# A change to a kernel

A Trainium2 kernel in raw Bass. Each change is traced through the code before it is run; then its result is given, and at the end why.

## The inputs

From the reference program:

~~~python
D_MODEL = 1024
BATCH = 1
SEQ = 512
DEPTH = 1
GRID_W = 64
CTX_LEN = 256
HEAD_DIM = 64
ATT_W = D_MODEL // 2
NA_HEADS = ATT_W // HEAD_DIM
NA_ROWS_MAX = 8
NA_COLS = 16
NA_QCOLS = 16
SG_W = D_MODEL // 4
SG_GROUPS = 4
SG_CHUNK = 128
CV_W = D_MODEL // 4
CV_GROUPS = 4
CV_KERNEL = 31
MIX_W = ATT_W + SG_W + CV_W
N_IN = 3 * ATT_W + 2 * SG_W + 2 * CV_W
D_FF = 256 * ((8 * D_MODEL // 3 + 255) // 256)
FFN_KERNEL = 3
EPS = 1e-6
NEG_INF = -1e30
ATT_HEADS = 8
ATT_WIDTH = ATT_HEADS * HEAD_DIM
CONV_GROUPS = 8
CONV_WIDTH = D_MODEL - ATT_WIDTH
CONV_K = 3
FFN_CONV_K = 3
D_FF_2 = 2816
Q_BLOCK = 128
RMS_EPS = 1e-6
IN_COLS = 3 * ATT_WIDTH + 3 * CONV_WIDTH + 2 * D_MODEL
IN_SPLITS = (ATT_WIDTH, 2 * ATT_WIDTH, 3 * ATT_WIDTH,
             3 * ATT_WIDTH + CONV_WIDTH, 3 * ATT_WIDTH + 2 * CONV_WIDTH,
             3 * ATT_WIDTH + 3 * CONV_WIDTH, 3 * ATT_WIDTH + 3 * CONV_WIDTH + D_MODEL)
_drawn_inputs = setup_inputs
def setup_inputs(seed=0):
    out = dict(first_inputs(seed))
    for name, value in second_inputs(seed + 1).items():
        if name != "x":
            out[name + "_2"] = value
    return out
def setup_inputs(seed=0):
    import zlib
    import numpy as np
    out = dict(_drawn_inputs(seed))
    spreads = {}
    factors = {'norm1_g': 2.992,
     'na_rpb': 4.91,
     'sg_norm_g': 6.116,
     'sg_norm_b': 8.0,
     'sg_b': 3.152,
     'cv_b': 8.0,
     'cv_norm_g': 18.297,
     'cv_norm_b': 40.027,
     'ffn_conv_b': 21.477,
     'norm2_g': 6.006}
    for name, (base, spread) in spreads.items():
        noise = np.random.default_rng([zlib.crc32(name.encode()), seed]).standard_normal(out[name].shape)
        drawn = base * np.exp(spread * noise) if base else spread * noise
        out[name] = __import__('jax').numpy.asarray(drawn.astype(out[name].dtype))
    for name, factor in factors.items():
        out[name] = (out[name] * factor).astype(out[name].dtype)
    return out
~~~

## The kernel

This version passes the check below. Parts that the changes do not touch are left out, as marked.

~~~python
from contextlib import ExitStack
import numpy as np
import concourse.bass as bass
from concourse import mybir
from concourse.alu_op_type import AluOpType as ALU
F32 = mybir.dt.float32
F32R = mybir.dt.float32r
ACT = mybir.ActivationFunctionType
AX = mybir.AxisListType
P = 128
D = 1024
KC = D // P
T = 512
TT = T // P
# ... lines 15 to 18 left out
ATT = HEADS * HD
AC = ATT // P
# ... lines 21 to 27 left out
FC = DFF // P
GRID_W = 64
ROWS = T // GRID_W
WIN = 16
SPAN = 32
GROUP = 8
CBLK = GRID_W // WIN
SPAN_START = [min(max(WIN * b - WIN // 2, 0), GRID_W - SPAN) for b in range(CBLK)]
SPAN_OFFS = sorted({SPAN_START[b] - WIN * b for b in range(CBLK)}, reverse=True)
SCALE = HD ** -0.5
EPS = 1e-6
NEG = -1e30
SLOT = 1024
# ... lines 41 to 53 left out
CONST_SIZES = [
    ("identity", P), ("group_mean", P), ("minus_ones", P), ("minus_tri", P), ("causal_neg", P),
# ... lines 56 to 58 left out
_at = 0
for _name, _n in CONST_SIZES:
    CONSTS[_name] = (_at, _n)
# ... lines 62 to 67 stand in the diff
OUT_ORDER = [0, 1, 4, 5, 6, 7, 2, 3]
OUT_SPLIT = 5
UP_TURN = 4
EARLY_SLOTS = (0, 1, 2, 3, 4, 5, 0, 1, 2, 3, 0, 1)
ADA_TILES = 8
EARLY_ROWS = KC
ROWS_BEFORE_NORM2 = 3 * KC
BETWEEN = [step for c in range(AC) for step in (("conv", c, 0), ("conv", c, 1), ("gate", 2 * c), ("conv", c, 2), ("gate", 2 * c + 1))]
# ... lines 76 to 79 left out
        self.io, self.load, self.tile_load, self.where, self.first, self.n_rows = io, [], [], [], {}, EARLY_ROWS
# ... lines 81 to 90 left out
        at = 0
# ... lines 92 to 114 left out
    l.tile("last", io["w_out_last"][:, :], OUT_SPLIT * P, 0, OUT_SPLIT)
# ... lines 116 to 147 left out
    fill, turn = [], [0]
# ... lines 149 to 178 left out
    total, done, order, at = sum(w for w, _ in fill), 0.0, [step for _, step in first_of_all], 0
# ... lines 180 to 196 left out
    pairs = AC * CBLK
# ... lines 198 to 209 left out
    order, at = [("between", 0)], 1
# ... lines 211 to 222 left out
def two_blocks(nc, io, out):
    with ExitStack() as whole:
        def sb(stack, name, shape, dt=F32):
            return stack.enter_context(nc.sbuf_tensor(name, shape, dt))
        def semaphore(name):
            return whole.enter_context(nc.semaphore(name))
        x = sb(whole, "x_res", [P, KC, T])
        h_hi = sb(whole, "h_hi", [P, KC, T], F32R)
        h_lo = sb(whole, "h_lo", [P, KC, T], F32R)
        cols = sb(whole, "cols_sb", [P, N_COLUMNS])
        consts = sb(whole, "consts_sb", [P, N_CONSTS])
        ones = sb(whole, "ones", [P, 1])
        mod = sb(whole, "mod", [P, 6 * KC])
        gain = sb(whole, "gain", [P, KC])
        squares = sb(whole, "squares", [P, 2, T])
# ... lines 238 to 243 stand in the diff
        raw = sb(whole, "raw_w", [P, RAW, SLOT])
        w_hi = sb(whole, "w_hi", [P, KEPT, SLOT], F32R)
        w_lo = sb(whole, "w_lo", [P, KEPT, SLOT], F32R)
        silu_c = sb(whole, "silu_c", [P, KC, 2])
        banks = whole.enter_context(nc.psum_tensor("banks", [P, 8, T], F32))
        bank = [banks[:, b, :] for b in range(8)]
        score_banks, turned_banks = banks[:, 0:2, :], banks[:, 2:4, :]
        with ExitStack() as modulated:
            silu_row = sb(modulated, "silu_row", [P, D])
# ... lines 253 to 285 left out
        with ExitStack() as branch:
# ... lines 287 to 291 left out
            with ExitStack() as stick:
# ... lines 293 to 297 left out
                with ExitStack() as undivided:
                    sp = sb(undivided, "sp", [P, STICK, T])
                sp_lo = sb(stick, "sp_lo", [P, STICK, T], F32R)
                minus = sb(stick, "minus", [P, 4 * P], F32R)
            with ExitStack() as merge:
# ... lines 303 to 309 stand in the diff
            y2_buf = sb(ffn2, "y2_buf", [P, KC, T])
        def col(name, i=0):
            at = COLUMNS[name][0] + i
            return cols[:, at:at + 1]
# ... lines 314 to 319 left out
        identity = const("identity")
# ... lines 321 to 325 left out
        sums, means, square_sums, stds, sg_factors = (stats[:, n * TT:(n + 1) * TT] for n in range(5))
        probs, probs_t = (squares, normed), (exact, probs_more)
        ada_sums = cv_scratch[:, :, 0:2 * P]
        factor, factor_ctx = cv_acc[:, 0, :], sg_square[:, :]
# ... lines 330 to 335 left out
            return a.rearrange("p (r g c) -> p r g c", r=ROWS, c=GROUP)
        low, high = slice(0, P // 2), slice(P // 2, P)
# ... lines 338 to 343 stand in the diff
            semaphore(f"in_{n}") for n in ("c", "cols", "consts", "crow", "xc", "sg_small", "vmid", "out"))
        s_bias = [semaphore(f"in_bias{i}") for i in range(2)]
        s_early = [semaphore(f"in_early{i}") for i in range(6)]
        s_x = [semaphore(f"in_x{i}") for i in range(KC // 2)]
        s_raw = [semaphore(f"in_raw{i}") for i in range(RAW)]
        s_hi = semaphore("tile_hi")
        s_lo = semaphore("tile_ready")
        s_used = semaphore("tile_used")
        s_cleared, s_modulation, s_ada_sums, s_selected = (semaphore(n) for n in ("cleared", "ada_tile", "ada_sums", "ada_selected"))
        s_row = semaphore("ada_row")
        s_ones, s_pads, s_silu_c, s_silu_row = (semaphore(n) for n in ("ones", "pads", "silu_c", "silu_row"))
        s_own = semaphore("vector_own")
        s_own_act = semaphore("scalar_own")
        class Count:
            def __init__(self, sem, base):
                self.sem, self.base = sem, base
            def at(self, n):
                return self.sem, self.base + n
            def chunk(self, k):
                return self.base + k + 1
        NORM_COUNTS = {"square": KC, "add": KC - 2, "sum": 1, "root": 1, "factor": 1, "spread": 1}
        norm_sems = [[semaphore(f"norm{i}_{n}") for n in NORM_COUNTS] for i in range(2)]
        norm_base = [[0] * len(NORM_COUNTS) for _ in range(2)]
        class NormSems:
            def __init__(self, at, **others):
                self.square, self.add, self.sum, self.root, self.factor, self.spread = (
                    Count(*of) for of in zip(norm_sems[at], norm_base[at]))
                for i, (n, counted) in enumerate(NORM_COUNTS.items()):
                    norm_base[at][i] += others.get(n, counted)
                self.bank, self.at = NORM_BANKS[at], at * TT
# ... lines 374 to 380 stand in the diff
            def __init__(self, plain, exact, both):
                self.plain, self.exact, self.hi, self.lo = (
                    Count(sem, KC * stages) for sem, stages in zip(input_sems, (plain, exact, both, both)))
        h_one, h_two, h_three, h_four = (InputSems(*n) for n in ((0, 0, 0), (0, 1, 1), (2, 1, 3), (4, 1, 5)))
        h_ctx = InputSems(0, 0, 0)
        h_ctx.plain, h_ctx.exact, h_ctx.hi, h_ctx.lo = (Count(semaphore(f"context_{n}"), 0) for n in ("plain", "exact", "hi", "lo"))
        s_factor, s_factor_ctx, s_xn, s_mods, s_gains, s_mod = (
            semaphore(n) for n in ("factor", "factor_ctx", "x_normed", "mods", "gains", "mod"))
        s_cv_gate, s_cv_in, s_tap_v = (semaphore(n) for n in ("cv_gate", "cv_in", "tap_v"))
        s_gelu_v, s_gelu_u, s_sg_turned, s_sg_copied, s_sg_centred, s_sg_root, s_sg_ready, s_sg_mixed, s_sg_done = (
            semaphore(n) for n in ("gelu_v", "gelu_u", "sg_turned", "sg_copied", "sg_centred", "sg_root", "sg_ready",
                                   "sg_mixed", "sg_done"))
        s_k_sum, s_k, s_v_sum, s_v, s_q = (semaphore(n) for n in ("k_sum", "k", "v_sum", "v", "q"))
        s_scores, s_max, s_exp, s_recip, s_probs, s_over, s_copied, s_values = (
            semaphore(n) for n in ("scores", "max", "exp", "recip", "probs", "over", "copied", "values"))
        s_gmean, s_gsquare, s_gcentred, s_groot, s_gfactor, s_gspread, s_gnorm, s_cv_out = (
            semaphore(n) for n in ("g_mean", "g_square", "g_centred", "g_root", "g_factor", "g_spread", "g_norm", "cv_out"))
        s_att, s_mix_hi, s_mix_lo, s_x1, s_late = (semaphore(n) for n in ("att", "mix_hi", "mix_lo", "x1", "late_out"))
# ... lines 399 to 404 stand in the diff
        s_cc, s_ccx, s_cc_centre, s_ccb, s_cnv_hi, s_cnv_lo, s_att_hi, s_att_lo = (
# ... lines 406 to 425 stand in the diff
        def stick_columns(n, j, t=None):
            b, at = stick_place(n, j)
            return b, slice(at + ((j if t is None else t) - j) * P, at + (TT - j) * P)
        VALUES_BANK, BETWEEN_BANKS = STICK, NORM_BANKS
        HALF = T // 2
        HALVES = [slice(0, HALF), slice(HALF, T)]
        NT = TT // 2
        FINAL_ORDER = (OUT_SPLIT, *range(OUT_SPLIT))
        ADA_BANKS = (4, 5, 4, NORM_BANKS[0])
        LATE_BANKS = (1, 2, 3, 4, 5)
        LAST_TWO = (OUT_SPLIT + 1, OUT_SPLIT + 2)
        TAP_PRODUCTS = 124
        PAIRS = [(c, b) for c in range(AC) for b in range(CBLK)]
        def last_two_bank(n, half):
            return 2 * half + n
# ... lines 441 to 446 stand in the diff
        def tensor_program(e):
            freed = {}
            def free(b):
                if b in freed:
                    e.wait_ge(*freed[b])
            def product(dst, lhs_hi, lhs_lo, rhs_hi, rhs_lo, first, last):
                e.matmul(dst, lhs_hi, rhs_lo, start=first, stop=False)
                e.matmul(dst, lhs_lo, rhs_hi, start=False, stop=False)
# ... lines 455 to 461 stand in the diff
                    hi, lo = tile_of(t + i)
                    for j in range(count):
                        k, w = k0 + j, slice(j * P, (j + 1) * P)
                        if i == 0 and j == 0:
                            free(b)
                        if ready is not None:
                            e.wait_ge(ready, need(k) if need else k + 1)
                        done = product(bank[b][:, :], hi[:, w], lo[:, w], src_hi[:, k, :], src_lo[:, k, :],
# ... lines 470 to 476 left out
            def side_by_side(t, banks, src_hi, src_lo, ready, need=None):
                parts = [tile_of(t + i) for i in range(2)]
                k0, count, _ = loads.where[t]
                for b in banks:
                    free(b)
                for j in range(count):
                    k, w = k0 + j, slice(j * P, (j + 1) * P)
                    e.wait_ge(ready, need(k) if need else k + 1)
                    for (hi, lo), b in zip(parts, banks):
                        done = product(bank[b][:, :], hi[:, w], lo[:, w], src_hi[:, k, :], src_lo[:, k, :], j == 0, j == count - 1)
                        if j == count - 1:
                            done.then_inc(s_used, 1)
            def half_steps(t, b, half, src_hi, src_lo, at=0, order=range(KC), ready=None, need=None, done=None):
                hi, lo = tile_of(t)
                tok = HALVES[half]
                for j, k in enumerate(order):
                    w = slice(j * P, (j + 1) * P)
                    if j == 0 and at == 0:
                        free(b)
                    if ready is not None:
                        e.wait_ge(ready, need(half, k))
                    last = product(bank[b][:, at:at + HALF], hi[:, w], lo[:, w], src_hi[:, k, tok], src_lo[:, k, tok], j == 0, j == KC - 1)
                    if j == KC - 1 and done is not None:
                        last.then_inc(done, 1)
                    yield
            def half_linear(*of, **more):
                for _ in half_steps(*of, **more):
                    pass
            def side_by_side_halves(half, tiles, banks, ready, need, done, between):
                steps = [half_steps(t, b, half, h_hi, h_lo, at=HALF * half, ready=ready, need=need, done=done) for t, b in zip(tiles, banks)]
                for k in range(KC):
                    for block_steps in steps:
                        next(block_steps)
                    if k in between:
                        between[k](1)
                for block_steps in steps:
                    for _ in block_steps:
                        pass
            def sum_over_partitions(b, part, nt, first, last):
                for t in range(nt):
                    done = e.matmul(bank[b][:, t:t + 1], part[:, t * P:(t + 1) * P], ones[:, :], start=(first and t == 0),
                                    stop=(last and t == nt - 1), skip_group_check=True)
                return done
            def norm_sum(n, total, last_part, nt):
                free(n.bank)
                e.wait_ge(s_ones, 1)
                e.wait_ge(*n.add.at(KC - 2))
                sum_over_partitions(n.bank, total, nt, True, False)
                e.wait_ge(*n.square.at(KC))
                sum_over_partitions(n.bank, last_part, nt, False, True).then_inc(n.sum.sem, 1)
# ... lines 527 to 530 left out
            def norm_spread(n, nt):
                e.wait_ge(*n.factor.at(1))
                e.wait_ge(s_consts, 16)
                spread(n.bank, rstd[:, n.at:n.at + nt], nt).then_inc(n.spread.sem, 1)
# ... lines 535 to 779 left out
                hi, lo = tile_of(W["last"])
# ... lines 781 to 942 left out
            def stick_values(c):
# ... lines 944 to 946 left out
                for j in range(TT):
                    for n, part in enumerate((low, high)):
                        h = 2 * c + n
                        b, columns = stick_columns(n, j)
# ... lines 951 to 955 left out
            for kind, *of in STEPS:
# ... lines 957 to 960 left out
                elif kind == "sums":
# ... lines 962 to 964 left out
            for o in range(KC):
                t = W["merge"] + 3 * o
                b = [(turn + 3 * o + n) % 6 for n in range(3)]
                linear(t, 1, b[0], h_hi, h_lo)
                linear(t + 1, 1, b[1], att_hi, att_lo, s_att_lo if o == 0 else None)
                linear(t + 2, 1, b[2], cnv_hi, cnv_lo, s_cnv_lo if o == 0 else None)
# ... lines 971 to 1002 stand in the diff
            for o in range(KC - 1):
                b = (turn + o) % 6
                linear(W["down2"] + 3 * o, 3, b, a2_hi, a2_lo, s_a2_lo.sem if o == 0 else None, s_a2_lo.chunk)
                freed[b] = s_y2.at(o + 1)
# ... lines 1007 to 1010 left out
            def last_product(half, i):
                t = W["down2"] + 3 * o + i
                k0, count, _ = loads.where[t]
                hi, lo = tile_of(t)
                b, tok = product_banks[half], HALVES[half]
# ... lines 1016 to 1045 left out
        def scalar_program(e):
            kept = 0
            def prepare(upto):
                nonlocal kept
# ... lines 1050 to 1058 stand in the diff
                    e.wait_ge(*n.add.at(k - ring))
                e.activation(part if k else total, src, ACT.Square, scale=scale).then_inc(n.square.sem, 1)
            def root(n, nt, count=1):
                e.wait_ge(*n.sum.at(count))
                e.wait_ge(s_cols, 16)
                e.activation(std[:, n.at:n.at + nt], bank[n.bank][:, 0:nt], ACT.Sqrt, scale=1.0 / D, bias=col("eps")).then_inc(n.root.sem, 1)
            def split_hi(src, dst, done):
                e.activation(dst, src, ACT.Copy).then_inc(done, 1)
            def modulated(k):
# ... lines 1068 to 1071 left out
                e.activation(grid_of(h_hi[:, k, :]), rows_of(x_normed(k)), ACT.Identity, scale=gains[:, k, 0:1],
                             bias=mods[:, k, 0:1]).then_inc(h_one.hi.sem, 1)
                e.activation(exact[:, k % 2, :], x_normed(k), ACT.Identity, scale=gains[:, k, 0:1],
                             bias=mods[:, k, 0:1]).then_inc(h_one.exact.sem, 1)
# ... lines 1076 to 1265 left out
                             bias=col("eps")).then_inc(n_two.root.sem, 1)
# ... lines 1267 to 1423 left out
            for o in range(KC):
                t, u, y = W["merge"] + 3 * o, gates[:, o, :], exact[:, o % 2, :]
                prepare(t + 5)
# ... lines 1427 to 1432 left out
                prepare(t + 6)
                e.wait_ge(s_m_sum, o + 1)
# ... lines 1435 to 1460 stand in the diff
                    e.wait_ge(s_used, W["up2"] + 2 * f + n + 1)
                    if f >= 2:
# ... lines 1463 to 1469 stand in the diff
                split_hi(u, a2_hi[:, f, :], s_a2_hi.sem)
            turn = (turn + 2 * FC) % 6
            e.preload_act_table(ACT.Sqrt)
            for o in range(KC - 1):
                prepare(W["down2"] + 3 * o + 5)
# ... lines 1475 to 1478 left out
                e.activation(squares[:, (o - 1) % 2, :] if o else exact[:, 0, :], b, ACT.Square).then_inc(s_last_sq, 1)
                e.activation(y2_buf[:, o, :], b, ACT.Copy).then_inc(s_y2.sem, 1)
            prepare(N_TILES)
            turn = (turn + KC - 1) % 6
            for half in range(2):
# ... lines 1484 to 1488 left out
                b = bank[(turn + half) % 6][:, 0:HALF]
                e.activation(squares[:, half, 0:HALF], b, ACT.Square).then_inc(s_last_sq, 1)
                e.activation(y2_buf[:, KC - 1, HALVES[half]], b, ACT.Copy).then_inc(s_y2_half, 1)
                e.wait_ge(s_last_sum, half + 1)
                e.activation(std[:, NT * half:NT * half + NT], bank[NORM_BANKS[half]][:, 0:NT], ACT.Sqrt, scale=1.0 / D,
                             bias=col("eps")).then_inc(s_last_root, 1)
        def vector_program(e):
            kept = own = taps = rows_done = 0
# ... lines 1497 to 1505 stand in the diff
                nonlocal own
                own += 1
                instruction.then_inc(s_own, 1)
            def then():
                e.wait_ge(s_own, own)
            def add(n, k, total, part):
                e.wait_ge(*n.square.at(k + 1))
                if k > 1:
                    e.wait_ge(*n.add.at(k - 1))
                e.tensor_tensor(total, total, part, ALU.add).then_inc(n.add.sem, 1)
            def reciprocal_root(n, nt):
                e.wait_ge(*n.root.at(1))
                e.reciprocal(rstd[:, n.at:n.at + nt], std[:, n.at:n.at + nt]).then_inc(n.factor.sem, 1)
# ... lines 1519 to 1923 left out
            e.wait_ge(*n_final.square.at(KC + 1))
            e.wait_ge(*n_final.add.at(KC - 2))
# ... lines 1926 to 1931 stand in the diff
                e.scalar_tensor_tensor(out=x[:, k, :], in0=x[:, k, :], scalar=col("final_norm_g", k), in1=bank[n_final.bank][:, :],
                                       op0=ALU.mult, op1=ALU.mult).then_inc(s_x1n, 1)
# ... lines 1934 to 1938 left out
            def stick_scores(c):
                for n, part in enumerate(STICK_PARTS):
# ... lines 1941 to 1943 left out
            def stick_split(c, n):
                part = STICK_PARTS[n]
# ... lines 1946 to 1980 left out
            for o in range(KC):
# ... lines 1982 to 1985 left out
                e.tensor_tensor(u, bank[(turn + 3 * o + 1) % 6][:, :], u, ALU.mult).then_inc(s_ga, 1)
                e.wait_ge(s_gate_c, o + 1)
                e.wait_ge(s_used, t + 3)
                e.tensor_tensor(y, bank[(turn + 3 * o + 2) % 6][:, :], y, ALU.mult).then_inc(s_gc, 1)
                low(t + 6)
                e.wait_ge(s_ga, o + 1)
                e.wait_ge(s_gc, o + 1)
                e.tensor_tensor(u, u, y, ALU.add).then_inc(s_m_sum, 1)
# ... lines 1994 to 2028 stand in the diff
                    src, w = bank[(turn + 2 * f + n) % 6][:, :], 3 * (n * FC + f)
                    e.wait_ge(*s_up2_centre.at(2 * f + n + 1))
# ... lines 2031 to 2041 stand in the diff
                if k > 1:
                    e.wait_ge(s_last_add, k - 1)
                e.tensor_tensor(exact[:, 0, :], exact[:, 0, :], squares[:, (k - 1) % 2, :], ALU.add).then_inc(s_last_add, 1)
# ... lines 2045 to 2051 left out
            for half in range(2):
                tok, at = HALVES[half], NT * half
# ... lines 2054 to 2059 left out
                for k in range(KC):
# ... lines 2061 to 2063 left out
                    if k not in POOL_CHUNKS:
                        e.wait_ge(*s_yn2.at(KC * half + k + 1))
                        e.tensor_tensor(x[:, k, tok], x[:, k, tok], y, ALU.add).then_inc(s_x3_v.sem, 1)
        def gpsimd_program(e):
            def bias(c):
                e.dma_start(biased[:, c % 2, :, :, :, :, :], io["bias"][c, :, :, :, :, :, :]).then_inc(s_bias[c % 2], 16)
            e.wait_ge(*h_ctx.lo.at(KC))
            bias(0)
            bias(1)
            e.wait_ge(s_row, EARLY_ROWS)
            e.wait_ge(s_v, TT)
            e.dma_start(v_mid[low, :, :], v_loc[high, 0:CBLK - 1, :]).then_inc(s_vmid, 16)
            e.dma_start(v_mid[high, :, :], v_loc[low, 1:CBLK, :]).then_inc(s_vmid, 16)
            e.dma_start(sg_small[:, :], io["sg_small"]).then_inc(s_sg_small, 16)
# ... lines 2078 to 2094 stand in the diff
                    e.wait_ge(*s_yn2.at(KC * half + k + 1))
                    e.tensor_tensor(x[:, k, tok], x[:, k, tok], y2_buf[:, k, tok], ALU.add).then_inc(s_x3_p.sem, 1)
        def sync_program(e):
            def load(first, beyond):
                for i in range(first, beyond):
                    if i >= RAW:
                        kind, _, _, n = loads.load[i - RAW]
# ... lines 2102 to 2105 left out
                    _, src, n, _ = loads.load[i]
# ... lines 2107 to 2181 left out
    for part in range(4):
# ... lines 2183 to 2202 left out
    small = {
        "ada_b": columns(i["ada_b"][0]),
        "ada_b4": np.repeat(columns(i["ada_b"][0])[:, :2 * KC].reshape(P, 2, KC).transpose(0, 2, 1), 2, axis=2).reshape(P, -1),
        "norm1_g2": np.repeat(columns(i["norm1_g"][0]), 2, axis=1), "norm2_g": columns(i["norm2_g"][0]),
        "final_norm_g": columns(i["final_norm_g"]), "cv_w": tap_columns(i["cv_w"][0]), "cv_b": columns(i["cv_b"][0]),
        "cv_norm_g": columns(i["cv_norm_g"][0]), "cv_norm_b": columns(i["cv_norm_b"][0]),
# ... lines 2209 to 2257 left out
~~~

## The check

Each version is built for the chip and then run in the instruction-level simulator with its race detector on. The run must end, and the outputs must be finite and agree with the reference within bounds. A version can fail by a data race, a semaphore race, a deadlock, NaN or inf, wrong values, a read of memory that it has not written, or a refusal by the build. The simulator fills memory that was never written with NaN and refuses most reads of bytes that still belong to an earlier tile.

## Change 1, to the kernel above

~~~diff
--- before.py
+++ after.py
@@ -62,6 +62,8 @@
     _at += _n
 N_CONSTS = _at
 KEPT = 3
+LATE_KEPT = 5
+OUT_UNITS = 11
 STICK = 5
 RAW = 3
 NORM_BANKS = (6, 7)
@@ -238,6 +240,7 @@
         normed = sb(whole, "normed", [P, 2, T])
         exact = sb(whole, "exact", [P, 2, T])
         small = sb(whole, "small", [P, TT])
+        x_total = sb(whole, "x_total", [P, TT])
         both_gains = sb(whole, "both_gains", [P, KC])
         std = sb(whole, "std", [P, 2 * TT])
         rstd = sb(whole, "rstd", [P, 2 * TT])
@@ -303,7 +306,11 @@
                 m_hi = sb(merge, "m_hi", [P, KC, T], F32R)
                 m_lo = sb(merge, "m_lo", [P, KC, T], F32R)
                 y_buf = sb(merge, "y_buf", [P, KC, T])
-                pairs = sb(merge, "square_pairs", [P, 4, T])
+                products = sb(merge, "products", [P, 4, T])
+        with ExitStack() as between_stages:
+            sb(between_stages, "late_place", [P, 2, T])
+            late_hi = sb(between_stages, "late_hi", [P, LATE_KEPT, SLOT], F32R)
+            late_lo = sb(between_stages, "late_lo", [P, LATE_KEPT, SLOT], F32R)
         with ExitStack() as ffn2:
             a2_hi = sb(ffn2, "a2_hi", [P, FC, T], F32R)
             a2_lo = sb(ffn2, "a2_lo", [P, FC, T], F32R)
@@ -338,6 +345,15 @@
         loads = load_order(io)
         W = loads.first
         N_TILES = len(loads.tile_load)
+        def kept_at(t):
+            n, ring = t - W["out2"], KC + 3
+            if n < 3:
+                return (w_hi[:, t % KEPT, :], w_lo[:, t % KEPT, :]), t - KEPT
+            if n < KC or ring <= n < ring + 3:
+                at = n - 3 if n < KC else n - ring
+                return (late_hi[:, at, :], late_lo[:, at, :]), W["out2"] - 1 if n < KC else t - KC
+            at = (W["out2"] + (n - KC if n < ring else n - ring - 3)) % KEPT
+            return (w_hi[:, at, :], w_lo[:, at, :]), t - KC if n < ring else t - 6 if n < ring + 6 else t - KEPT
         row_load = [i for i, entry in enumerate(loads.load) if entry[0] == "row"]
         MIXER, STEPS = mixer_order(W), stick_order()
         s_c, s_cols, s_consts, s_crow, s_xc, s_sg_small, s_vmid, s_out = (
@@ -374,7 +390,8 @@
         n_one, n_ctx, n_two = NormSems(0, add=KC - 1), NormSems(0), NormSems(0, square=KC + 2, add=KC + 1, sum=2, root=2, factor=2, spread=2)
         n_final = NormSems(1, square=KC + 1, add=KC - 1)
         n_three = NormSems(0, square=KC + 1, add=KC, sum=2, root=2, factor=2, spread=2)
-        n_post, n_four = NormSems(1), NormSems(0)
+        n_post = NormSems(1, square=OUT_UNITS, add=OUT_UNITS - 3, sum=4, root=2, factor=2, spread=2)
+        n_four = NormSems(0, square=OUT_UNITS, add=OUT_UNITS - 3, sum=0, root=2, factor=2, spread=0)
         n_final.bank = NORM_BANKS[0]
         input_sems = [semaphore(f"input_{n}") for n in ("plain", "exact", "hi", "lo")]
         class InputSems:
@@ -399,6 +416,7 @@
         s_up_centre, s_up_conv, s_up_silu, s_up_act, s_a_hi, s_a_lo = (
             semaphore(n) for n in ("up_centre", "up_conv", "up_silu", "up_act", "a_hi", "a_lo"))
         s_x1f, s_x1n, s_down_half = semaphore("x1_ffn"), semaphore("x1_normed"), Count(s_late, OUT_SPLIT + 1)
+        s_out2_half = Count(s_late, OUT_SPLIT + 2)
         s_minus, s_qk2, s_v2_sum, s_v2 = (semaphore(n) for n in ("minus", "qk2", "v2_sum", "v2"))
         s_zsum, s_third, s_zabs, s_zexp, s_zln, s_spf, s_sp, s_zall, s_zexpw, s_zval, s_gate_raw = (
             semaphore(f"stick_{n}") for n in ("scores", "third", "abs", "exp", "ln", "softplus", "sp", "sums", "weights", "values", "gate"))
@@ -406,20 +424,15 @@
             semaphore(n) for n in ("cc", "ccx", "cc_centre", "ccb", "cnv_hi", "cnv_lo", "att_hi", "att_lo"))
         s_gate_a, s_gate_c, s_ga, s_gc, s_m_sum, s_m_hi, s_m_lo = (
             semaphore(n) for n in ("gate_a", "gate_c", "gated_a", "gated_c", "merged", "m_hi", "m_lo"))
-        s_y, s_yn, s_x2_v, s_x2_p, s_pair = (semaphore(n) for n in ("y", "y_normed", "x2_v", "x2_p", "pair"))
+        s_y, s_yn, s_x2_v, s_x2_p = (semaphore(n) for n in ("y", "y_normed", "x2_v", "x2_p"))
+        s_x1_total, s_cross, s_cross_add, s_x2_total = (semaphore(n) for n in ("x1_total", "cross", "cross_add", "x2_total"))
         s_up2_centre, s_up2_conv, s_up2_gelu, s_up2_act, s_a2_hi, s_a2_lo = (
             Count(sem, FC) for sem in (s_up_centre, s_up_conv, s_up_silu, s_up_act, s_a_hi, s_a_lo))
         s_y2_half, s_last, s_last_sq, s_last_add, s_last_sum, s_last_root, s_last_f, s_last_spread = (
             semaphore(n) for n in ("y2_half", "last", "last_square", "last_add", "last_sum", "last_root", "last_factor",
                                    "last_spread"))
-        s_y2, s_yn2, s_x3_v, s_x3_p = Count(s_y, KC), Count(s_yn, KC), Count(s_x2_v, KC - 2), Count(s_x2_p, 2)
+        s_y2, s_yn2, s_x3_v, s_x3_p = Count(s_y, OUT_UNITS), Count(s_yn, 2 * KC), Count(s_x2_v, 2 * KC), Count(s_x2_p, 0)
         POOL_CHUNKS = (1, 4)
-        def by_engine(k, vector, pool):
-            if k in POOL_CHUNKS:
-                return pool, POOL_CHUNKS.index(k) + 1
-            return vector, k + 1 - sum(c < k for c in POOL_CHUNKS)
-        def x2_by(k):
-            return by_engine(k, s_x2_v, s_x2_p)
         STICK_PARTS = (slice(0, 2), slice(2, STICK))
         def stick_place(n, j):
             return {0: (n, 0), 1: (2 + n, 0), 2: (4, n * 2 * P), 3: (2 + n, 3 * P)}[j]
@@ -441,6 +454,12 @@
         def piece(half, k):
             i = KC * half + k
             return normed[:, i // 2 % 2, HALVES[i % 2]]
+        OUTPUT_UNITS = [(o, slice(0, T)) for o in range(KC - 3)] + [(o, HALVES[half]) for half in range(2) for o in range(KC - 3, KC)]
+        Y_SQUARES, CROSS, SCALED_SQUARES = range(3)
+        totals = [exact[:, 0, :], products[:, 0, :], products[:, 1, :]]
+        parts_of = [exact[:, 1, :], products[:, 2, :], products[:, 3, :]]
+        def added_before(u):
+            return sum(1 for v in range(1, u) if OUTPUT_UNITS[v][0] < KC - 1)
         def early_at(i):
             slot = EARLY_SLOTS[i]
             return early[:, slot, :, :], (s_early[slot], 16 * EARLY_SLOTS[:i + 1].count(slot))
@@ -455,7 +474,7 @@
                 return e.matmul(dst, lhs_hi, rhs_hi, start=False, stop=last)
             def tile_of(t):
                 e.wait_ge(s_lo, t + 1)
-                return w_hi[:, t % KEPT, :], w_lo[:, t % KEPT, :]
+                return kept_at(t)[0]
             def linear_steps(t, n_tiles, b, src_hi, src_lo, ready=None, need=None):
                 for i in range(n_tiles):
                     k0, count, _ = loads.where[t + i]
@@ -971,32 +990,67 @@
                 freed[b[0]], freed[b[1]], freed[b[2]] = (s_gate_c, o + 1), (s_ga, o + 1), (s_gc, o + 1)
             turn = (turn + 3 * KC) % 6
             side_by_side(W["out2"], (turn, (turn + 1) % 6), m_hi, m_lo, s_m_lo)
-            for o in range(KC):
+            for o in range(KC - 3):
                 b = (turn + o) % 6
                 if o >= 2:
                     linear(W["out2"] + o, 1, b, m_hi, m_lo)
-                freed[b] = (s_y, o + 1)
+                freed[b] = n_four.square.at(o + 1)
+            SUMS_BANKS = (NORM_BANKS[1], (turn + KC - 1) % 6)
+            def output_sum(half, what):
+                for part in (totals[what], parts_of[what]):
+                    for n in range(NT):
+                        at = what * NT + n
+                        done = e.matmul(bank[SUMS_BANKS[half]][:, at:at + 1], part[:, (NT * half + n) * P:(NT * half + n + 1) * P], ones[:, :],
+                                        start=(at == 0 and part is totals[what]), stop=True, skip_group_check=True)
+                return done
+            def output_squares(half):
+                last = OUT_UNITS - 3 * (1 - half)
+                free(SUMS_BANKS[half])
+                e.wait_ge(*n_post.add.at(added_before(last)))
+                e.wait_ge(*n_post.square.at(last))
+                output_sum(half, Y_SQUARES).then_inc(n_post.sum.sem, 1)
+            def output_sums(half):
+                last = OUT_UNITS - 3 * (1 - half)
+                e.wait_ge(*n_post.root.at(half + 1))
+                e.wait_ge(s_cross_add, added_before(last))
+                e.wait_ge(s_cross, last)
+                output_sum(half, CROSS)
+                e.wait_ge(*n_four.add.at(added_before(last)))
+                e.wait_ge(*n_four.square.at(last))
+                output_sum(half, SCALED_SQUARES).then_inc(n_post.sum.sem, 1)
+                freed[SUMS_BANKS[half]] = (s_x2_total, half + 1)
+            def output_spreads(half):
+                free(NORM_BANKS[half])
+                e.wait_ge(*n_post.factor.at(half + 1))
+                e.wait_ge(*n_four.factor.at(half + 1))
+                for n, norm in enumerate((n_post, n_four)):
+                    for t in range(NT):
+                        i, columns = norm.at + NT * half + t, slice(HALF * n + t * P, HALF * n + (t + 1) * P)
+                        done = e.matmul(bank[NORM_BANKS[half]][:, columns], rstd[:, i:i + 1].to_broadcast([P, P]), identity, start=True, stop=True)
+                done.then_inc(n_post.spread.sem, 1)
+            for u in range(KC - 3, OUT_UNITS):
+                o, half = (u, 0) if u < KC else (u - 3, 1)
+                b = (turn + o) % 6
+                for j, _ in enumerate(half_steps(W["out2"] + o, b, half, m_hi, m_lo, done=s_used if half else s_late)):
+                    if (u, j) == (KC, 3):
+                        output_squares(0)
+                    elif (u, j) == (KC, 7):
+                        output_sums(0)
+                    elif (u, j) == (KC + 1, 7):
+                        output_spreads(0)
+                freed[b] = n_four.square.at(u + 1)
             turn = (turn + KC) % 6
-            norm_sum(n_post, exact[:, 0, :], squares[:, 0, :], TT)
-            norm_spread(n_post, TT)
-            freed[n_post.bank] = (s_yn, KC)
-            free(n_four.bank)
-            for k in range(KC):
-                if k >= KC - 2:
-                    e.wait_ge(*n_four.square.at(k + 1))
-                    done = sum_over_partitions(n_four.bank, pairs[:, k % 4, :], TT, False, k == KC - 1)
-                elif k % 2:
-                    e.wait_ge(s_pair, k // 2 + 1)
-                    done = sum_over_partitions(n_four.bank, pairs[:, k % 4 - 1, :], TT, k == 1, False)
-                else:
-                    continue
-                done.then_inc(n_four.sum.sem, 1)
-            norm_spread(n_four, TT)
-            freed[n_four.bank] = h_four.plain.at(KC)
-            side_by_side(W["up2"], (turn, (turn + 1) % 6), h_hi, h_lo, h_four.lo.sem, h_four.lo.chunk)
+            def fourth_ready(half, k):
+                return h_four.lo.chunk(KC * half + k)
+            places = [(turn + n) % 6 for n in range(LATE_KEPT)]
+            tiles = [W["up2"] + n for n in range(LATE_KEPT)]
+            side_by_side_halves(0, tiles, places, h_four.lo.sem, fourth_ready, None, {1: output_squares, 2: output_sums, 6: output_spreads})
+            side_by_side_halves(1, tiles, places, h_four.lo.sem, fourth_ready, s_used, {})
+            for half in range(2):
+                freed[NORM_BANKS[half]] = h_four.plain.at(KC * (half + 1))
             for o in range(2 * FC):
                 b = (turn + o) % 6
-                if o >= 2:
+                if o >= LATE_KEPT:
                     linear(W["up2"] + o, 1, b, h_hi, h_lo)
                 freed[b] = s_up2_conv.at(o + 1)
             turn = (turn + 2 * FC) % 6
@@ -1050,9 +1104,10 @@
                 for t in range(kept, min(upto, N_TILES)):
                     i, n = loads.tile_load[t], loads.where[t][2]
                     e.wait_ge(s_raw[i % RAW], 16 * (i // RAW + 1))
-                    if t >= KEPT:
-                        e.wait_ge(s_used, t - KEPT + 1)
-                    e.activation(w_hi[:, t % KEPT, 0:n], raw[:, i % RAW, 0:n], ACT.Copy).then_inc(s_hi, 1)
+                    (hi, _), last = kept_at(t)
+                    if last >= 0:
+                        e.wait_ge(s_used, last + 1)
+                    e.activation(hi[:, 0:n], raw[:, i % RAW, 0:n], ACT.Copy).then_inc(s_hi, 1)
                 kept = max(kept, upto)
             def square(n, k, src, total, part, ring=2, scale=1.0):
                 if k > ring:
@@ -1435,26 +1490,64 @@
                 split_hi(u, m_hi[:, o, :], s_m_hi)
             turn = (turn + 3 * KC) % 6
             e.preload_act_table(ACT.Sqrt)
-            for o in range(KC):
-                prepare(min(W["out2"] + o + 3, W["up2"] + 1))
+            def output_unit(u):
+                o, tok = OUTPUT_UNITS[u]
+                src = bank[(turn + o) % 6][:, 0:tok.stop - tok.start]
+                if added_before(u):
+                    e.wait_ge(*n_post.add.at(added_before(u)))
+                e.activation((parts_of if u else totals)[Y_SQUARES][:, tok], src, ACT.Square).then_inc(n_post.square.sem, 1)
+                e.activation(y_buf[:, o, tok], src, ACT.Copy, scale=col("norm_mix_post_2", o)).then_inc(s_y, 1)
+                if added_before(u):
+                    e.wait_ge(*n_four.add.at(added_before(u)))
+                e.activation((parts_of if u else totals)[SCALED_SQUARES][:, tok], src, ACT.Square,
+                             scale=col("norm_mix_post_2", o)).then_inc(n_four.square.sem, 1)
+            def post_root(half):
+                at = n_post.at + NT * half
+                e.wait_ge(*n_post.sum.at(2 * half + 1))
+                e.activation(std[:, at:at + NT], bank[(NORM_BANKS[1], (turn + KC - 1) % 6)[half]][:, 0:NT], ACT.Sqrt, scale=1.0 / D,
+                             bias=col("eps")).then_inc(n_post.root.sem, 1)
+            def fourth_root(half):
+                at = n_four.at + NT * half
+                e.wait_ge(s_x2_total, half + 1)
+                e.activation(std[:, at:at + NT], small[:, NT * half:NT * half + NT], ACT.Sqrt).then_inc(n_four.root.sem, 1)
+            def fourth_hi(half, k):
+                e.wait_ge(*h_four.plain.at(KC * half + k + 1))
+                split_hi(piece(half, k), h_hi[:, k, HALVES[half]], h_four.hi.sem)
+            e.wait_ge(s_m_lo, KC)
+            prepare(W["out2"] + 5)
+            for o in range(KC - 3):
+                prepare(W["out2"] + (7, 8, 10, 11, 12)[o])
                 e.wait_ge(s_used, W["out2"] + o + 1)
-                b = (turn + o) % 6
-                square(n_post, o, bank[b][:, :], exact[:, 0, :], squares[:, (o - 1) % 2, :])
-                e.activation(y_buf[:, o, :], bank[b][:, :], ACT.Copy).then_inc(s_y, 1)
+                output_unit(o)
+            prepare(W["up2"] + LATE_KEPT)
+            for o in range(KC - 3, KC):
+                e.wait_ge(*s_out2_half.at(o - KC + 4))
+                output_unit(o)
+            post_root(0)
+            e.wait_ge(s_used, W["out2"] + KC - 2)
+            output_unit(KC)
+            fourth_root(0)
+            prepare(W["up2"] + LATE_KEPT + 1)
+            e.wait_ge(s_used, W["out2"] + KC - 1)
+            output_unit(KC + 1)
+            fourth_hi(0, 0)
+            fourth_hi(0, 1)
+            fourth_hi(0, 2)
+            e.wait_ge(s_used, W["out2"] + KC)
+            output_unit(KC + 2)
+            fourth_hi(0, 3)
+            post_root(1)
+            fourth_hi(0, 4)
+            fourth_hi(0, 5)
+            fourth_root(1)
+            fourth_hi(0, 6)
+            fourth_hi(0, 7)
+            for k in range(KC):
+                fourth_hi(1, k)
+            e.preload_act_table(ACT.Gelu_apprx_tanh)
             turn = (turn + KC) % 6
-            prepare(W["up2"] + 2)
-            root(n_post, TT)
-            for k in range(KC):
-                e.wait_ge(*x2_by(k))
-                if k >= 4:
-                    e.wait_ge(*n_four.sum.at((k - 4) // 2 + 1))
-                e.activation(pairs[:, k % 4, :], x[:, k, :], ACT.Square).then_inc(n_four.square.sem, 1)
-            root(n_four, TT, KC // 2 + 1)
-            for k in range(KC):
-                e.wait_ge(*h_four.plain.at(k + 1))
-                split_hi(exact[:, k % 2, :], h_hi[:, k, :], h_four.hi.sem)
             for f in range(FC):
-                prepare(W["up2"] + 2 * f + (4 if f else 3))
+                prepare(W["up2"] + ((7, 9)[f] if f < 2 else 2 * f + 4))
                 u, y = normed[:, f % 2, :], exact[:, f % 2, :]
                 b = [(turn + 2 * f + n) % 6 for n in range(2)]
                 for n, (dst, w) in enumerate(((u, 3 * f + 2), (y, 3 * (FC + f) + 2))):
@@ -1463,7 +1556,7 @@
                         e.wait_ge(*s_a2_lo.at(f - 1))
                     e.activation(dst, bank[b[n]][:, :], ACT.Copy, scale=col("conv_ffn_w_2", w)).then_inc(s_up2_centre.sem, 1)
                     if n == 0:
-                        prepare(W["up2"] + 2 * f + 4)
+                        prepare(W["up2"] + max(2 * f + 4, 8))
                 e.wait_ge(*s_up2_conv.at(2 * f + 2))
                 e.activation(y, y, ACT.Gelu_apprx_tanh).then_inc(s_up2_gelu.sem, 1)
                 e.wait_ge(*s_up2_act.at(f + 1))
@@ -1497,9 +1590,9 @@
             def low(upto):
                 nonlocal kept
                 for t in range(kept, min(upto, N_TILES)):
-                    i, n, s = loads.tile_load[t], loads.where[t][2], t % KEPT
+                    i, n, (hi, lo) = loads.tile_load[t], loads.where[t][2], kept_at(t)[0]
                     e.wait_ge(s_hi, t + 1)
-                    e.tensor_tensor(w_lo[:, s, 0:n], raw[:, i % RAW, 0:n], w_hi[:, s, 0:n].bitcast(F32),
+                    e.tensor_tensor(lo[:, 0:n], raw[:, i % RAW, 0:n], hi[:, 0:n].bitcast(F32),
                                     ALU.subtract).then_inc(s_lo, 1)
                 kept = max(kept, upto)
             def step(instruction):
@@ -1926,6 +2019,10 @@
             e.tensor_tensor(exact[:, 0, :], exact[:, 0, :], squares[:, 0, :], ALU.add).then_inc(n_final.add.sem, 1)
             low(W["qk2"] + 5)
             reciprocal_root(n_final, TT)
+            e.wait_ge(*n_final.factor.at(1))
+            step(e.tensor_tensor(x_total[:, :], rstd[:, n_final.at:n_final.at + TT], std[:, n_three.at:n_three.at + TT], ALU.mult))
+            then()
+            e.tensor_tensor(x_total[:, :], x_total[:, :], x_total[:, :], ALU.mult).then_inc(s_x1_total, 1)
             low(W["qk2"] + 6)
             e.wait_ge(*n_final.spread.at(1))
             for k in range(KC):
@@ -1994,35 +2091,110 @@
                 e.wait_ge(s_m_hi, o + 1)
                 e.tensor_tensor(m_lo[:, o, :], u, m_hi[:, o, :].bitcast(F32), ALU.subtract).then_inc(s_m_lo, 1)
             turn = (turn + 3 * KC) % 6
-            for o in range(KC):
-                low(min(W["out2"] + o + 3, W["up2"] + 1))
-                if o >= 2:
-                    add(n_post, o - 1, exact[:, 0, :], squares[:, (o - 2) % 2, :])
+            def cross(u):
+                o, tok = OUTPUT_UNITS[u]
+                if added_before(u):
+                    e.wait_ge(s_cross_add, added_before(u))
+                e.wait_ge(s_y, u + 1)
+                e.tensor_tensor((parts_of if u else totals)[CROSS][:, tok], x[:, o, tok], y_buf[:, o, tok], ALU.mult).then_inc(s_cross, 1)
+            def output_add(u, what, part_sem, add_sem):
+                tok = OUTPUT_UNITS[u][1]
+                e.wait_ge(*part_sem)
+                if added_before(u):
+                    e.wait_ge(*add_sem.at(added_before(u)))
+                e.tensor_tensor(totals[what][:, tok], totals[what][:, tok], parts_of[what][:, tok], ALU.add).then_inc(add_sem.sem, 1)
+            def output_unit(u):
+                cross(u)
+                if u:
+                    output_add(u, Y_SQUARES, n_post.square.at(u + 1), n_post.add)
+                    output_add(u, CROSS, (s_cross, u + 1), Count(s_cross_add, 0))
+                    output_add(u, SCALED_SQUARES, n_four.square.at(u + 1), n_four.add)
+            def post_factor(half):
+                at = n_post.at + NT * half
+                e.wait_ge(*n_post.root.at(half + 1))
+                e.reciprocal(rstd[:, at:at + NT], std[:, at:at + NT]).then_inc(n_post.factor.sem, 1)
+            def fourth_total(half):
+                tokens = slice(NT * half, NT * half + NT)
+                f, v = rstd[:, n_post.at + NT * half:n_post.at + NT * half + NT], small[:, tokens]
+                sums = bank[(NORM_BANKS[1], (turn + KC - 1) % 6)[half]]
+                e.wait_ge(*n_post.sum.at(2 * half + 2))
+                e.wait_ge(*n_post.factor.at(half + 1))
+                step(e.tensor_tensor(v, sums[:, SCALED_SQUARES * NT:SCALED_SQUARES * NT + NT], f, ALU.mult))
+                then()
+                step(e.scalar_tensor_tensor(out=v, in0=sums[:, CROSS * NT:CROSS * NT + NT], scalar=2.0, in1=v, op0=ALU.mult, op1=ALU.add))
+                then()
+                step(e.tensor_tensor(v, v, f, ALU.mult))
+                then()
+                e.wait_ge(s_x1_total, 1)
+                step(e.scalar_tensor_tensor(out=v, in0=v, scalar=1.0 / D, in1=x_total[:, tokens], op0=ALU.mult, op1=ALU.add))
+                then()
+                e.tensor_scalar(v, v, EPS, None, ALU.max).then_inc(s_x2_total, 1)
+            def fourth_factor(half):
+                at = n_four.at + NT * half
+                e.wait_ge(*n_four.root.at(half + 1))
+                e.reciprocal(rstd[:, at:at + NT], std[:, at:at + NT]).then_inc(n_four.factor.sem, 1)
+            def added_y(half, k):
+                i, tok = KC * half + k, HALVES[half]
+                if k == 0:
+                    e.wait_ge(*n_post.spread.at(half + 1))
+                    e.wait_ge(s_y, OUT_UNITS - 3 * (1 - half))
+                    e.wait_ge(s_cross, OUT_UNITS - 3 * (1 - half))
+                e.tensor_tensor(y_buf[:, k, tok], y_buf[:, k, tok], bank[NORM_BANKS[half]][:, 0:HALF], ALU.mult).then_inc(s_yn, 1)
+                e.wait_ge(s_yn, i + 1)
+                e.tensor_tensor(x[:, k, tok], x[:, k, tok], y_buf[:, k, tok], ALU.add).then_inc(s_x2_v, 1)
+            def fourth_plain(half, k):
+                i = KC * half + k
+                if i >= 4:
+                    e.wait_ge(*h_four.lo.at(i - 3))
+                e.wait_ge(s_x2_v, i + 1)
+                e.scalar_tensor_tensor(out=piece(half, k), in0=x[:, k, HALVES[half]], scalar=col("norm_ffn_pre_2", k),
+                                       in1=bank[NORM_BANKS[half]][:, HALF:T], op0=ALU.mult, op1=ALU.mult).then_inc(h_four.plain.sem, 1)
+            def fourth_lo(half, k):
+                e.wait_ge(*h_four.hi.at(KC * half + k + 1))
+                e.tensor_tensor(h_lo[:, k, HALVES[half]], piece(half, k), h_hi[:, k, HALVES[half]].bitcast(F32),
+                                ALU.subtract).then_inc(h_four.lo.sem, 1)
+            low(W["out2"] + 5)
+            for o in range(KC - 3):
+                low(W["out2"] + (7, 8, 10, 11, 12)[o])
+                output_unit(o)
+            low(W["up2"] + LATE_KEPT)
+            output_unit(KC - 3)
+            output_unit(KC - 2)
+            cross(KC - 1)
+            post_factor(0)
+            fourth_total(0)
+            fourth_factor(0)
+            output_unit(KC)
+            added_y(0, 0)
+            added_y(0, 1)
+            fourth_plain(0, 0)
+            low(W["up2"] + LATE_KEPT + 1)
+            for k in range(KC - 1):
+                if k + 2 < KC:
+                    added_y(0, k + 2)
+                fourth_plain(0, k + 1)
+                fourth_lo(0, k)
+                if k == 0:
+                    output_unit(KC + 1)
+                elif k == 2:
+                    cross(KC + 2)
+                elif k == 3:
+                    post_factor(1)
+                    fourth_total(1)
+                elif k == 5:
+                    fourth_factor(1)
+            added_y(1, 0)
+            added_y(1, 1)
+            fourth_lo(0, KC - 1)
+            fourth_plain(1, 0)
+            for k in range(KC):
+                if k + 2 < KC:
+                    added_y(1, k + 2)
+                if k + 1 < KC:
+                    fourth_plain(1, k + 1)
+                fourth_lo(1, k)
             turn = (turn + KC) % 6
-            low(W["up2"] + 2)
-            reciprocal_root(n_post, TT)
-            e.wait_ge(*n_post.spread.at(1))
-            e.wait_ge(s_y, KC)
-            for k in range(KC):
-                e.scalar_tensor_tensor(out=y_buf[:, k, :], in0=y_buf[:, k, :], scalar=col("norm_mix_post_2", k),
-                                       in1=bank[n_post.bank][:, :], op0=ALU.mult, op1=ALU.mult).then_inc(s_yn, 1)
-                if k not in POOL_CHUNKS:
-                    e.wait_ge(s_yn, k + 1)
-                    e.tensor_tensor(x[:, k, :], x[:, k, :], y_buf[:, k, :], ALU.add).then_inc(s_x2_v, 1)
-            reciprocal_root(n_four, TT)
-            def fourth_lo(k):
-                e.wait_ge(*h_four.hi.at(k + 1))
-                e.tensor_tensor(h_lo[:, k, :], exact[:, k % 2, :], h_hi[:, k, :].bitcast(F32), ALU.subtract).then_inc(h_four.lo.sem, 1)
-            e.wait_ge(*n_four.spread.at(1))
-            for k in range(KC):
-                if k >= 2:
-                    e.wait_ge(*h_four.lo.at(k - 1))
-                e.scalar_tensor_tensor(out=exact[:, k % 2, :], in0=x[:, k, :], scalar=col("norm_ffn_pre_2", k),
-                                       in1=bank[n_four.bank][:, :], op0=ALU.mult, op1=ALU.mult).then_inc(h_four.plain.sem, 1)
-                if k >= 1:
-                    fourth_lo(k - 1)
-            fourth_lo(KC - 1)
-            low(W["up2"] + 3)
+            low(W["up2"] + 7)
             for f in range(FC):
                 u, y = normed[:, f % 2, :], exact[:, f % 2, :]
                 for n, dst in enumerate((u, y)):
@@ -2031,11 +2203,13 @@
                     step(before(src, dst, col("conv_ffn_w_2", w), 2))
                     then()
                     before(src, dst, col("conv_ffn_w_2", w + 1), 1).then_inc(s_up2_conv.sem, 1)
+                    if n == 0:
+                        low(W["up2"] + 8)
                 e.wait_ge(*s_up2_gelu.at(f + 1))
                 e.tensor_tensor(u, u, y, ALU.mult).then_inc(s_up2_act.sem, 1)
                 e.wait_ge(*s_a2_hi.at(f + 1))
                 e.tensor_tensor(a2_lo[:, f, :], u, a2_hi[:, f, :].bitcast(F32), ALU.subtract).then_inc(s_a2_lo.sem, 1)
-                low(W["up2"] + 2 * f + 6)
+                low(W["up2"] + (2 * f + 6 if f else 9))
             turn = (turn + 2 * FC) % 6
             def last_add(k):
                 e.wait_ge(s_last_sq, k + 1)
@@ -2078,17 +2252,6 @@
             for c in range(2, AC):
                 e.wait_ge(s_max, CBLK * (c - 1))
                 bias(c)
-            def add_chunk(k):
-                e.wait_ge(s_yn, k + 1)
-                e.tensor_tensor(x[:, k, :], x[:, k, :], y_buf[:, k, :], ALU.add).then_inc(s_x2_p, 1)
-            def pair(k):
-                e.wait_ge(*n_four.square.at(k + 1))
-                e.tensor_tensor(pairs[:, k % 4 - 1, :], pairs[:, k % 4 - 1, :], pairs[:, k % 4, :], ALU.add).then_inc(s_pair, 1)
-            add_chunk(1)
-            pair(1)
-            pair(3)
-            add_chunk(4)
-            pair(5)
             for half in range(2):
                 for k in POOL_CHUNKS:
                     tok = HALVES[half]
~~~

### Trace

1. The hunks in order.
- Constants `LATE_KEPT`=5, `OUT_UNITS`=11; a 16-byte `x_total`; `square_pairs` becomes `products`, same shape.
- `late_place`, `late_hi`, `late_lo` at the place of `branch` and `ffn2`.
- `kept_at` replaces `t % KEPT`.
- `n_post`/`n_four` counts and bases of `s_y2`, `s_yn2`, `s_x3_*` move; `s_pair` goes, four semaphores come.
- Tensor: last three out2 tiles in halves, sums in banks 7 and `(turn+7)%6`, spreads in 6 and 7, five up2 tiles by halves.
- Scalar and vector: unit-wise squares, cross sums, `fourth_*`; new `prepare`/`low` limits. GpSimd: x2 work removed.

2. Weight slots. With n = t - W["out2"], ring = 11: n 0–2 use the old ring. n 3–7 use late 0–4 after `W["out2"] - 1`. n 8–10 use slots (W+0..2)%3 with last t-8, which is n 0–2, the same slots. n 11–13 use late 0–2, last t-8, n 3–5, again the same slots. n 14–16 return to (W+0..2)%3 with last t-6, n 8–10. From n=17 the distance is 3. Every predecessor is the tile that held the slot.

3. Does late memory hit something live? 4096 + 2·20480 = 45056 bytes, exactly `a2_hi` (22·2048). So `a2_hi` f=0,1 lie in `late_place`, f=2,3 in late_hi slot 0. Slots 0–2 last hold up2 tiles 3, 4, 5. At f=2 the scalar queue has waited `s_used` ≥ W["up2"]+6 before `split_hi`, so all three are consumed. On the early side, the first late write (n=3) follows `e.wait_ge(s_m_lo, KC)`; the merge loop's `prepare(t + 6)` ends at n=2. That covers the merge operands and `gates`. The branch tensors' lines are left out, so whether they fill 44 KiB before `m_hi` is not visible.

4. Counts. `added_before` gives 0,0,1,2,3,4,5,6,6,7,8 for u=0..10 and 8 for 11; the vector adds units 1–6, 8, 9, eight in all, matching OUT_UNITS-3. `s_y` gets 11, `s_yn` 16, `s_x2_v` 16, `s_x2_p` 0, matching the new bases. `n_post.sum` reaches 4; post_root waits 1 and 3, fourth_total 2 and 4. `s_out2_half` sits at OUT_SPLIT+2, one past `s_down_half`'s base; the increments of the latter are left out.

5. Parts and totals. Unit u writes `parts_of` only after all `added_before(u)` adds. Unit 7's part stays in half 0 and unit 8 writes half 1, so nothing is lost before `output_sum(0, …)`. Units 7 and 10 are never added; the tensor sums total and part. Only `at == 0` with the total has start; that clears the bank's bits, the other columns overwrite, and the second part accumulates, as the Trainium skill states under PSUM for `first_mm`.

6. Bank traffic. Bank 7 for half 0: `output_sums(0)` waits root 1, so no write meets the scalar read; the vector reads after sum 2. Half 1's sums use turn+1, the bank of o=7, after `free` on `n_four.square.at(11)`, which is later on the scalar FIFO than the other two reads. The up2 places begin at turn+8, so are turn+2,3,4,5,0; turn+1 is spared. Tile 5 then takes turn+1 after `s_x2_total` 2. The spread of half 1 writes bank 7 after `s_x2_total` 1, which follows the last read of it.

7. Half units reuse columns 0:HALF: u=8 on u=5's bank waits `n_four.square.at(6)`; u=9 waits 7; u=10 waits 8. Each is behind the preceding copy.

8. Can the three queues lock? Tensor at (8,3) needs square 8 and add 6: scalar unit 7 and vector unit 6 supply them. (8,7) needs root 1, cross 8, adds 6; unit 8's `s_used` is already attached. Vector `fourth_total(0)` follows sum 2. Scalar unit 8 needs only adds 6, then `fourth_root(0)`; `fourth_factor(0)` follows. The spread at (9,7) frees `added_y(0,0)`. Vector unit 8 precedes that, so scalar unit 9 has add 7.

9. Later trips. Vector k=0 gives plain 2, lo 1 and unit 9; k=2 gives plain 4, lo 3, then `cross(10)` needs s_y 11. Scalar unit 10 comes after `fourth_hi(0,2)` with add 8, so it arrives. `lo(0,3)` needs hi 4, next on scalar. Tensor's `output_squares(1)` after k=1 and `output_sums(1)` after k=2 need only lo 1–3 and finished sums. `fourth_root(1)` follows `fourth_hi(0,5)`, whose plain comes at vector k=4. `output_spreads(1)` after k=6 needs lo 7, written at vector k=6, before `added_y(1,0)` waits for it; lo 8 comes after. No cycle.

10. Pieces: four half slots; i waits lo ≥ i-3, so slot i-4's readers are done. At f=0 the scalar's overwrite of `normed[:,0]` follows `s_used` of up2 tile 0, which needed all 16 lo counts. The `exact` totals were read earlier on the tensor queue.

11. up2 weights. f=0: tiles 6, then 7 after the first centre; f=1: tile 8 (waits tile 2); f=3: tile 9 (waits tile 6); f=4: tiles 10 and 11 (wait 7, 8). `low` follows with 7, 8, 9, then 10 at the end of f=2 and 12 at the end of f=3. Scalar reaches each limit without needing that `low`, and tile 8 has its low part by then. In the out2 loop both queues use 7, 8, 10, 11, 12, so raw reuse stays three deep.

12. Values. `y_buf` holds g·y. v = ((S·f + 2C)·f)/D + x_total is the mean square of x + f·g·y, plus EPS. `x_total` = (rstd_final·std_three)²; it is right if `n_three` squares the un-normalised gained x, whose lines are left out. The n_three root wait is also unseen, but `low(W["qk2"] + 5)` there implies its products are underway. Each chained vector operation has `then()` or a wait, and each takes one PSUM operand.

13. GpSimd's removed adds are replaced by the vector's `added_y` for all chunks; half 0 changes x only after `s_cross` ≥ 8, half 1 after 11. `s_x3_p` starts at 0 accordingly.

14. No fault is found. The riskiest access is the late weight area under `branch` and `a2_hi`, closed by `e.wait_ge(s_m_lo, KC)` and the f=2 `s_used` wait. Remaining doubt lies in unseen branch sizes, the `s_late` count and the `n_three` scaling. The forecast is a pass.

Verdict before the run: it passes the check (chance of passing: 77 in 100).

### Result

The version passed the check. It also gave the right result on a Trainium2 chip.

## Why change 1 passed

A near version failed with a data race:

~~~text
PsumBankConflict: PSUM bank conflict (core 0): PE WRITE(banks) and the earlier Activation READ(banks) both use PSUM bank 2, partitions 0-31, and nothing orders them: the earlier instruction is Activation instruction #592 and engine PE is only synchronized with Activation instructions through #575.
Prior Instruction I-9387 : ACT Activation wait:S[norm0_add]>=34 out=[dt.float32@products_set+1536:[[2048, 128], [1, 256]]] in=[dt.float32@banks_set+1024:[[4096, 128], [1, 256]], 0, dt.float32@cols_sb_set+281:[[447, 128], [1, 1]], 0] func=ActivationFunctionType.Square  update:S[norm0_square]++1
[cut]
~~~

From that version to this one (the hunks that bear on the fault; 7 others are left out):

~~~diff
--- before.py
+++ after.py
@@ -1017,31 +1020,24 @@
                 output_sum(half, SCALED_SQUARES).then_inc(n_post.sum.sem, 1)
                 freed[SUMS_BANKS[half]] = (s_x2_total, half + 1)
-            def post_spread(half):
+            def output_spreads(half):
                 free(NORM_BANKS[half])
                 e.wait_ge(*n_post.factor.at(half + 1))
-                at = n_post.at + NT * half
-                for n in range(NT):
-                    done = e.matmul(bank[NORM_BANKS[half]][:, n * P:(n + 1) * P], rstd[:, at + n:at + n + 1].to_broadcast([P, P]), identity,
-                                    start=True, stop=True)
+                e.wait_ge(*n_four.factor.at(half + 1))
+                for n, norm in enumerate((n_post, n_four)):
+                    for t in range(NT):
+                        i, columns = norm.at + NT * half + t, slice(HALF * n + t * P, HALF * n + (t + 1) * P)
+                        done = e.matmul(bank[NORM_BANKS[half]][:, columns], rstd[:, i:i + 1].to_broadcast([P, P]), identity, start=True, stop=True)
                 done.then_inc(n_post.spread.sem, 1)
-            def fourth_spread(half):
-                e.wait_ge(*n_four.factor.at(half + 1))
-                at = n_four.at + NT * half
-                for n in range(NT):
-                    done = e.matmul(bank[NORM_BANKS[half]][:, HALF + n * P:HALF + (n + 1) * P], rstd[:, at + n:at + n + 1].to_broadcast([P, P]),
-                                    identity, start=True, stop=True)
-                done.then_inc(n_four.spread.sem, 1)
-            for o in range(KC - 3, KC):
-                half_linear(W["out2"] + o, (turn + o) % 6, 0, m_hi, m_lo, done=s_late)
-            for o in range(KC - 3, KC):
+            for u in range(KC - 3, OUT_UNITS):
+                o, half = (u, 0) if u < KC else (u - 3, 1)
                 b = (turn + o) % 6
-                for j, _ in enumerate(half_steps(W["out2"] + o, b, 1, m_hi, m_lo, at=HALF, done=s_used)):
-                    if (o, j) == (KC - 3, 4):
+                for j, _ in enumerate(half_steps(W["out2"] + o, b, half, m_hi, m_lo, done=s_used if half else s_late)):
+                    if (u, j) == (KC, 3):
+                        output_squares(0)
+                    elif (u, j) == (KC, 7):
                         output_sums(0)
-                    elif (o, j) == (KC - 2, 0):
-                        post_spread(0)
-                    elif (o, j) == (KC - 2, 6):
-                        fourth_spread(0)
-                freed[b] = n_four.square.at(OUT_UNITS - KC + 1 + o)
+                    elif (u, j) == (KC + 1, 7):
+                        output_spreads(0)
+                freed[b] = n_four.square.at(u + 1)
             turn = (turn + KC) % 6
             def fourth_ready(half, k):
@@ -1497,5 +1493,5 @@
             def output_unit(u):
                 o, tok = OUTPUT_UNITS[u]
-                src = bank[(turn + o) % 6][:, tok]
+                src = bank[(turn + o) % 6][:, 0:tok.stop - tok.start]
                 if added_before(u):
                     e.wait_ge(*n_post.add.at(added_before(u)))
~~~

The weakest place is the reuse of a PSUM bank by the second token half of out2 tiles 5–7 while ScalarE still reads the first half. `half_steps(W["out2"] + o, b, half, ...)` now leaves `at` at 0, so `if j == 0 and at == 0: free(b)` runs. `freed[b] = n_four.square.at(u + 1)` makes u=8 wait for six scaled squares, the sixth being unit 5's last read; u=9 and u=10 wait for seven and eight.

The near version wrote the second half with `at=HALF`, so `free(b)` was skipped, and it set `freed[b]` only after that half. Its message shows the ScalarE read: bank 2, 256 columns, into `products` at +1536, which is `products[:, 3, :]`, waiting on add 34. The `NormSems(0)` add base is 7+6+9+8=30, so `added_before(u)` is 4 and the read is unit 5's scaled square. The PE instruction is cut off; it is likely tile 5's second half.

Different columns do not help. The message applies the bank rule, and the Trainium skill's PSUM page likewise says that two engines on one bank × quadrant collide even at disjoint columns. The read now uses `0:tok.stop - tok.start`, matching the new placement.

The trace in hindsight. The forecast was right. Step 7 decided it: it found that units 8, 9 and 10 wait for squares 6, 7 and 8 before reusing the banks, which is the order that the near version lacked.

Step 12 has a false detail: "each takes one PSUM operand". In `fourth_total` only the first two operations read `sums`; the other three take none. The legality conclusion stands. Step 2's "Every predecessor is the tile that held the slot" does not fit n 3–7: tile `W["out2"] - 1` sat in the old ring, and the late slots held no tile before. Step 9's "need only" leaves out that `output_sums(1)` also waits for root 2; `post_root(1)` gives it after `fourth_hi(0, 3)`, so there is still no cycle.

Steps 3, 4 and 12 leaned on left-out lines: the size of the branch tensors, the `s_late` increments, and what `n_three` squares. The pass settles these for the check, and the chip result agrees. Step 14 named the late weight area as riskiest, while the near failure was in the banks of step 7.

To carry over. When a matmul output is split into halves that share a PSUM bank and another engine reads the first half without waiting for the second, check that the second half's first write waits for that engine's last read of the first half, even at disjoint columns, and that no condition such as `at == 0` skips that wait.
